# A change to a kernel

A Trainium2 kernel in raw Bass. Each change is traced through the code before it is run; then its result is given, and at the end why.

## The inputs

From the reference program:

~~~python
D_MODEL = 1024
BATCH = 1
SEQ = 1024
DEPTH = 1
HEAD = 64
RMS_EPS = 1e-6
A_WIDTH = D_MODEL
A_HEADS = A_WIDTH // HEAD
DECAY_LORA = 64
ICL_LORA = 64
GATE_LORA = 128
VRES_LORA = 32
A_COLS = 3 * A_WIDTH + DECAY_LORA + ICL_LORA + GATE_LORA
A_SPLITS = (A_WIDTH, 2 * A_WIDTH, 3 * A_WIDTH, 3 * A_WIDTH + DECAY_LORA, 3 * A_WIDTH + DECAY_LORA + ICL_LORA)
GN_EPS = 64e-5
DILATION_GROUPS = ((128, 1), (512, 4), (2048, 16))
B_HEADS_PER_GROUP = 4
B_HEADS = B_HEADS_PER_GROUP * len(DILATION_GROUPS)
B_WIDTH = B_HEADS * HEAD
B_OUT = B_HEADS_PER_GROUP * HEAD
B_COLS = 3 * B_WIDTH
DIL_BLOCK = 128
ROPE_THETA = 10000.0
C_WIDTH = D_MODEL
C_GROUPS = 8
C_CHUNK = 128
C_COLS = 2 * C_WIDTH
LN_EPS = 1e-5
N_BRANCHES = 3
GATE_COLS = N_BRANCHES * D_MODEL
IN_COLS = A_COLS + B_COLS + C_COLS + GATE_COLS
IN_SPLITS = (A_COLS, A_COLS + B_COLS, A_COLS + B_COLS + C_COLS)
N_GROUPS = 4
EXPERTS_PER_GROUP = 8
N_EXPERTS = N_GROUPS * EXPERTS_PER_GROUP
TOP_K = 2
~~~

The reference program's inputs, by name, type and shape:

~~~text
x: float32 [1, 1024, 1024]
norm_mix: float32 [1, 1024]
w_in: float32 [1, 1024, 10752]
mu_a: float32 [1, 3328]
w_decay0: float32 [1, 1024]
w_decay2: float32 [1, 64, 1024]
a0: float32 [1, 1024]
a2: float32 [1, 64, 1024]
g2: float32 [1, 128, 1024]
k_k: float32 [1, 1024]
k_a: float32 [1, 1024]
r_k: float32 [1, 16, 64]
lnx_w: float32 [1, 1024]
lnx_b: float32 [1, 1024]
vres_mu: float32 [0, 32]
vres_w1: float32 [0, 1024, 32]
vres_w2: float32 [0, 32, 1024]
vres_b: float32 [0, 1024]
sgu_ln_w: float32 [1, 1024]
sgu_ln_b: float32 [1, 1024]
sgu_ws: float32 [1, 8, 128, 128]
sgu_bs: float32 [1, 8, 128]
gate_b: float32 [1, 3, 1024]
w_pa: float32 [1, 1024, 1024]
w_pb: float32 [1, 256, 1024]
w_pc: float32 [1, 1024, 1024]
w_out: float32 [1, 1024, 1024]
norm_ffn: float32 [1, 1024]
router_grp: float32 [1, 1024, 4]
router_grp_b: float32 [1, 4]
router_exp: float32 [1, 1024, 32]
router_exp_b: float32 [1, 32]
moe_w1: float32 [1, 32, 1024, 512]
moe_w3: float32 [1, 32, 1024, 512]
moe_w2: float32 [1, 32, 512, 1024]
norm_final: float32 [1024]
~~~

## The kernel

This version passes the check below. Parts that the changes do not touch are left out, as marked.

~~~python
from contextlib import ExitStack
import concourse.bass as bass
from concourse import mybir
import numpy as np
F32 = mybir.dt.float32
I32 = mybir.dt.int32
U32 = mybir.dt.uint32
U8 = mybir.dt.uint8
ALU = mybir.AluOpType
ACT = mybir.ActivationFunctionType
AX = mybir.AxisListType
ds = bass.ds
P = 128
T = 1024
D = 1024
KT = D // P
NT = T // P
HALF = 512
HEAD = 64
A_WIDTH = D
PAIRS = A_WIDTH // P
# ... lines 22 to 33 left out
WIDE_UNITS = (*range(LEAD_UNITS), LAST_WINDOW, SIDE_UNITS - 1)
# ... lines 35 to 38 left out
A_COLS = 3 * A_WIDTH + 256
# ... lines 40 to 43 left out
C_WIDTH = D
IN_COLS = A_COLS + B_COLS + 2 * C_WIDTH + 3 * D
COL_B = A_COLS
# ... lines 47 to 52 left out
N_GROUPS = 4
PER_GROUP = 8
N_EXPERTS = N_GROUPS * PER_GROUP
FF = D // 2
SLOTS = P
HALF_SLOTS = SLOTS // 2
STATIC_EXPERTS = (0, 2, 1)
STATIC_HALVES = 2
STATIC = len(STATIC_EXPERTS)
TOP = STATIC
WHOLE = 13
SMALL = N_EXPERTS - WHOLE
UNITS = WHOLE - STATIC_HALVES // 2 + (SMALL + 1) // 2
# ... lines 66 to 68 left out
RING = 10
# ... lines 70 to 75 left out
def unit_order():
# ... lines 77 to 84 left out
    first = [(tuple(range(STATIC_HALVES)), 0)] + [((r,), r - shared) for r in range(STATIC_HALVES, STATIC)]
# ... lines 86 to 91 left out
ROWS = {}
# ... lines 93 to 97 left out
N_ROWS = _n
# ... lines 99 to 146 left out
class Steps:
    def __init__(self, sem, names, lead):
        self.sem, self.names, self.lead, self.seen = sem, names, lead, 0
    def start(self, engine):
        engine.sem_inc(self.sem, self.lead * len(self.names))
# ... lines 152 to 155 left out
    def after(self, name, i=0):
        return (i + self.lead) * len(self.names) + self.names.index(name) + 1
class Kit:
    def __init__(self, nc, tag, ctx, cleared_later=None):
        self.nc, self.tag, self.ctx, self.cleared_later = nc, tag, ctx, cleared_later
    def sb(self, name, shape, dt=F32):
        return self.ctx.enter_context(self.nc.sbuf_tensor(f"{self.tag}_{name}", shape, dt))
    def ps(self, name, shape, dt=F32):
        return self.ctx.enter_context(self.nc.psum_tensor(f"{self.tag}_{name}", shape, dt))
    def sem(self, name):
        if self.cleared_later is not None:
            self.cleared_later.append(self.nc.alloc_semaphore(f"{self.tag}_{name}"))
            return self.cleared_later[-1]
        return self.ctx.enter_context(self.nc.semaphore(f"{self.tag}_{name}"))
    def steps(self, name, names, lead=1):
        return Steps(self.sem(name), names, lead)
def weight_columns(w, col, n):
    return w[:, ds(col, n)].rearrange("(k p) n -> p k n", p=P)
def norm_block(nc, k, x, table_rows, ident_d, hT, table, ident, xt, diag, junk, stat, warm, blank, rows, pp, next_loads, next_clears, next_products):
# ... lines 175 to 182 left out
    mean, rstd, scaled, moved = (k.sem(f"norm_{n}") for n in ("mean", "rstd", "scaled", "hT"))
    turned = k.sem("norm_turned")
    prow = pp[:, 4, 0:N_ROWS]
    def bank2(b):
        return pp[:, b:b + 2, :].rearrange("p a n -> p (a n)")
    with nc.Block() as block:
# ... lines 189 to 198 left out
        def _(act):
            act.dma_start(rows, table_rows).then_inc(rows_in, 16)
            act.dma_start(ident[:, :], ident_d).then_inc(ident_in, 16)
# ... lines 202 to 220 left out
        def _(dve):
# ... lines 222 to 226 left out
            def scale(t):
                dve.wait_ge(squares, t + 1)
                dve.tensor_scalar(stat[:, t, 1:2], stat[:, t, 0:1], 1.0 / D, RMS_EPS, ALU.mult, ALU.add).then_inc(mean, 1)
# ... lines 230 to 236 left out
                dve.tensor_scalar(diag[t % 2], ident[:, :], stat[:, t, 2:3], None, ALU.mult).then_inc(scaled, 1)
# ... lines 238 to 240 left out
            dve.tensor_copy(table[:, :], prow).then_inc(table_ok, 1)
# ... lines 242 to 247 left out
        def _(pe):
# ... lines 249 to 253 left out
            pe.transpose(prow, rows, ident[0:N_ROWS, 0:N_ROWS]).then_inc(table_t, 1)
            for t in range(NT):
# ... lines 256 to 258 left out
                for kt in range(KT):
                    mm = pe.matmul(bank2(2 * (t % 2))[:, kt * P:(kt + 1) * P], xt[t][:, kt * P:(kt + 1) * P], diag[t % 2],
                                   start=True, stop=True)
                mm.then_inc(turned, 1)
                if t * P > HALF:
                    if t == HALF // P + 1:
# ... lines 265 to 271 stand in the diff
        J = NCH // 2
        NG = 2
        GJ = J // NG
        M = 2 * J
        GM = M // NG
        one_bd = spare_w[:, 0, :]
        below = k.sb("below", [P, CH + 1])
        strict, upto = below[:, 0:CH], below[:, 1:CH + 1]
        fold = spare_w[:, 1, 0:CH]
        lfold = k.sb("lfold", [P, 2, CH])
# ... lines 282 to 289 stand in the diff
        kx, v, icl, pw, pinv, kk, sq, Y, y_out = (
            k.sb(n, [P, T]) for n in ("k", "v", "icl", "pw", "pinv", "kk", "sq", "Y", "y_out"))
        sig, Bh, Kh, cs = pinv, kk, sq, pw
        bonus = [k.sb(f"bonus{u}", [P, T]) for u in range(2)]
# ... lines 294 to 301 left out
        Sf = k.sb("Sf", [P, 2, CH])
        gb = k.sb("gb", [P, GRID, GRID])
        tb = k.sb("tb", [P, GRID, GRID])
# ... lines 305 to 311 stand in the diff
        vmean = k.sb("vmean", [P, M])
        side_z = {n: k.sb(f"side_z{n}", [P, HALF]) for n in ("x", "e1", "e2")}
        scr = LY[:, :, :, :, :].rearrange("p c y j n -> p (c y j n)")
        pp = k.ps("pp", [P, 8, HALF])
        const_in = k.sem("const_in")
        lora_w_in = k.sem("lora_w_in")
        cleared = k.sem("cleared")
        lora_mm = k.sem("lora_mm")
        lora_act = k.sem("lora_act")
        lora_dve = k.sem("lora_dve")
        omp_set = k.sem("omp_set")
# ... lines 323 to 344 left out
        PM = sems("pe", "w a v kk rk g var gram turn Z0 X4 T4 N4 X5 N5 UT ER LY S Y")
        PA = sems("act", "k r v sig icl sq P Pinv root yroot yq TT Z0 U LY")
        PV = sems("dve", "kadd kk cs ka kf radd rk2 vadd kmax rp kn kt pl Kh rt at b bt Bh bonus G UP step nb "
                         "Xf TN N5 diag E RH S0 Sf Y vm vc Yv Yp Yn Yl Yb Yg")
        mu = ROWS["mu_a"][0]
        first = ROWS["w_decay0"][0]
# ... lines 351 to 356 left out
        def bank2(b):
            return pp[:, b:b + 2, :].rearrange("p a n -> p (a n)")
# ... lines 359 to 424 left out
        def corner(u, tile, lower):
            if u == FREE_TILES:
                return wt[tile][:, HK * lower:HK * lower + HK, :]
            return raw_of(u)[:, HK * lower:HK * lower + HK, tile * P:(tile + 1) * P]
# ... lines 429 to 431 left out
        def raw_landed(engine, u):
            if u == FREE_TILES:
                engine.wait_ge(free_in, 32)
            else:
                engine.wait_ge(side_w_in[u == 1], 16 if u == 1 else 16 * (u + (u == 0) - (u > FREE_TILES)))
# ... lines 437 to 440 left out
        def projection(sp, j, p):
            sp.dma_start(wt[j], weight_columns(w_in, j * A_WIDTH + p * P, P)).then_inc(wt_in[j], 16)
# ... lines 443 to 446 left out
        def side_weights(sp, u):
            sp.dma_start(raw_of(u), weight_columns(w_in, side_place(u)[0], 2 * P)).then_inc(side_w_in[u == 1], 16)
        def first_loads(sp):
            sp.dma_start(side_raw[:, :, :], weight_columns(w_in, 3 * A_WIDTH, 2 * P)).then_inc(lora_w_in, 16)
# ... lines 451 to 481 left out
        def _(sp):
# ... lines 483 to 485 left out
            sp.wait_ge(pair_mm, pair_product(0, "M1"))
            sp.wait_ge(pair_sums, 4)
            projection(sp, 2, 0)
            def next_side(u):
                sp.wait_ge(side_mm, side_product({2: 0, FREE_TILES + 1: LAST_WINDOW}.get(u, u - 1), "M4") + 1)
                side_weights(sp, u)
            def free_tiles():
                sp.wait_ge(pair_mm, pair_product(PAIRS - 1, "M4"))
                sp.wait_ge(PM["v"], 2 * PAIRS)
                for tile in range(2):
                    col = side_place(FREE_TILES)[0] + tile * P
                    sp.dma_start(wt[tile], weight_columns(w_in, col, P)).then_inc(free_in, 16)
            for p in range(PAIRS):
                if p + 1 == PAIRS:
                    free_tiles()
                if p + 1 < PAIRS:
# ... lines 502 to 505 left out
                    sp.wait_ge(pair_mm, pair_product(p, "M4"))
# ... lines 507 to 517 left out
                sp.dma_start(gb[:, :, :], blocks_g[:, :, :]).then_inc(diag_in, 16)
                if p + 1 < PAIRS:
                    sp.wait_ge(pair_mm, pair_product(p + 1, "M1"))
# ... lines 521 to 523 left out
                sp.dma_start(blocks_t[:, :, :], tb[:, :, :]).then_inc(inv_out, 16)
                sp.wait_ge(PV["nb"], p + 1)
                sp.dma_start(blocks_n[:, :, :], nb[:, :, :]).then_inc(inv_out, 16)
                sp.wait_ge(inv_out, 32 * p + 32)
                sp.wait_ge(blank, 2 * p + 2)
                for src, place in ((blocks_t, inverse), (blocks_n, inverse_turned)):
# ... lines 530 to 533 left out
                if p >= 1:
                    sp.wait_ge(PM["g"], 2 * p)
                    lora(sp, 2, p)
                    sp.wait_ge(PV["Yg"], 2 * p)
                    sp.dma_start(ya_d[(p - 1) * P:p * P, :], y_out[:, :]).then_inc(y_stored, 16)
                for g in range(NG):
# ... lines 540 to 545 stand in the diff
                sp.wait_ge(side_stored[n], 16 * count * SIDE_UNITS)
            sp.wait_ge(y_stored, 16 * PAIRS)
            sp.wait_ge(w0_in, 16)
        @block.tensor
        def _(pe):
            def project(bank, w, h):
                for kt in range(KT):
                    mm = pe.matmul(pp[:, bank, :], w[:, kt, :], hT[:, kt, h * HALF:(h + 1) * HALF],
# ... lines 554 to 560 left out
            B11, B21, B22 = hT[:, 0:HK, 0:HALF], hT[:, HK:KT, 0:HALF], hT[:, HK:KT, HALF:T]
# ... lines 562 to 565 left out
            def ready(u, name):
# ... lines 567 to 603 left out
                if name == "M1" and u == LAST_WINDOW:
                    pe.wait_ge(PV["Yg"], 2 * PAIRS - 4)
# ... lines 606 to 633 left out
            def paired(p, name):
# ... lines 635 to 637 left out
                if name == "M2":
# ... lines 639 to 641 left out
                    if p >= 3:
                        pe.wait_ge(PV["Yg"], 2 * p - 4)
# ... lines 644 to 684 left out
            def project_v(p, h):
# ... lines 686 to 690 left out
                project(V_BANK[h], wt[2], h).then_inc(PM["v"], 1)
# ... lines 692 to 699 left out
            def lora_g(p, banks=(5, 6)):
# ... lines 701 to 703 left out
                elif p + 1 < PAIRS:
                    pe.wait_ge(PV["Yg"], 2 * p)
                for h in range(2):
                    across(banks[h], lw[:, 2, :], lo[:, 1, :], h).then_inc(PM["g"], 1)
            def sum_var(p, banks=(0, 1)):
# ... lines 709 to 711 left out
                if p + 1 == PAIRS:
                    pe.wait_ge(PV["Yg"], 2 * p)
                head_sums(banks, y_out).then_inc(PM["var"], 1)
# ... lines 715 to 777 left out
            def chunks(p, g):
# ... lines 779 to 811 left out
                t4.then_inc(PM["T4"], 1)
# ... lines 813 to 911 left out
            for p in range(PAIRS):
# ... lines 913 to 918 left out
                if p + 1 < PAIRS:
# ... lines 920 to 927 left out
                    paired(p + 1, "M5")
                    paired(p + 1, "M4")
                    paired(p + 1, "M3")
# ... lines 931 to 940 left out
                    chunks(p, g)
            pe.wait_ge(PV["Y"], 2 * PAIRS)
            lora_g(PAIRS - 1, (0, 3))
# ... lines 944 to 949 stand in the diff
                product, dst = {"x": ("M2", half(kx, 0)), "e1": ("M6", half(kx, 1)), "e2": ("M7", half(r_of(p), 1)),
                                "C21": ("M4", half(r_of(p), 0))}[name]
                act.wait_ge(pair_mm, pair_product(p, product))
# ... lines 953 to 956 left out
                act.activation(dst, pp[:, PAIR_BANK[product], :], ACT.Copy).then_inc(pair_copied, 1)
# ... lines 958 to 967 left out
            def shifted_k(p):
# ... lines 969 to 971 left out
                act.activation(scr[:, 1:T], kx[:, 0:T - 1], ACT.Copy, scale=column(MU_K, p)).then_inc(PA["k"], 1)
            def shifted_r(p):
# ... lines 974 to 976 left out
                act.activation(scr[:, 1:T], r_of(p)[:, 0:T - 1], ACT.Copy, scale=column(MU_R, p)).then_inc(PA["r"], 1)
# ... lines 978 to 1102 left out
            def chunks(p, g):
# ... lines 1104 to 1120 left out
                act.activation(LY[:, :, :, :, :].rearrange("p c y j n -> p (c y j n)"), bank2(2), ACT.Copy).then_inc(PA["LY"], 1)
# ... lines 1122 to 1212 left out
        def _(dve):
            dve.tensor_scalar(lom[:, :], table[:, mu + 24:mu + 26], -1.0, 1.0, ALU.mult, ALU.add).then_inc(lora_dve, 1)
            dve.tensor_scalar(omp[:, :], table[:, first:first + 8 * N_PAIR], -1.0, 1.0, ALU.mult, ALU.add).then_inc(omp_set, 1)
            B11, B12, B21, B22 = (hT[:, HK * lower:HK * lower + HK, h * HALF:(h + 1) * HALF] for lower in range(2) for h in range(2))
# ... lines 1217 to 1227 left out
            def pair_add(p, name):
                product, copy, dst = {"C11": ("M1", "x", half(kx, 0)), "C22": ("M5", "e2", half(r_of(p), 1)),
# ... lines 1230 to 1261 left out
            def side_add(u, name):
                dst, product, after = {"C11": ("x", "M2" if u in WIDE_UNITS else "M1", "x"), "F": ("e1", "M5", "e1"),
# ... lines 1264 to 1286 left out
                dve.tensor_scalar(rn[:, :], icl[:, :], column(K_A, p), rest(K_A, p), ALU.mult, ALU.add).then_inc(PV["ka"], 1)
# ... lines 1288 to 1396 left out
            def variance(p):
                dve.wait_ge(PM["var"], p + 1)
                dve.tensor_scalar(y_out[:, :], bank2(0 if p + 1 < PAIRS else 5), 1.0 / HEAD, GN_EPS, ALU.mult, ALU.add).then_inc(PV["Yv"], 1)
# ... lines 1400 to 1409 left out
            def gated(p):
                dve.wait_ge(PV["Yb"], p + 1)
                for h in range(2):
                    dve.wait_ge(PM["g"], 2 * p + h + 1)
                    dve.tensor_tensor(half(y_out, h), half(Y, h), pp[:, 5 + h if p + 1 < PAIRS else 3 * h, :], ALU.mult).then_inc(PV["Yg"], 1)
# ... lines 1415 to 1432 left out
            def chunks(p, g, other):
# ... lines 1434 to 1446 left out
                dve.wait_ge(PM["T4"], n + 1)
# ... lines 1448 to 1493 left out
                if g == 0 and p:
                    dve.wait_ge(PV["Yb"], p)
                    dve.wait_ge(PV["Yg"], 2 * p)
# ... lines 1497 to 1575 left out
            side_add(SIDE_UNITS - 1, "C22")
            side_add(SIDE_UNITS - 1, "C12")
    nc.clear_and_free_semaphores(marks)
    nc.all_engine_barrier()
# ... lines 1580 to 1586 stand in the diff
        NQK = 2 * B_WIDTH // P
        UNITS_QK = NQK // 2
        HK = KT // 2
        VB = 4
        w = k.sb("w", [P, 2, KT, P])
        wv = k.sb("wv", [P, KT, B_OUT])
        causal = k.sb("causal", [P, P])
        vb = [k.sb(f"vb{u}", [P, C_WIDTH])[:, :] for u in range(2)] + [rows[:, u, :] for u in range(2)]
        t2, cos, sin, lnw, lnb = (rows[:, i, :] for i in range(2, 7))
        tmp, wsT, bias = (rows[:, i, :].rearrange("p (g n) -> p g n", g=GROUPS) for i in range(7, 10))
        st = [k.sb(f"st{u}", [P, 2, 6]) for u in range(2)]
        ag = [k.sb(f"ag{u}", [P, 2]) for u in range(2)]
        rs = [k.sb(f"rs{u}", [P, 1]) for u in range(2)]
        pp = k.ps("pp", [P, 8, HALF])
        w_s = [k.sem(f"w_s{u}") for u in range(4)]
        wv_s = [k.sem(f"wv_s{g}") for g in range(3)]
        const_in = k.sem("const_in")
        ln_in = k.sem("ln_in")
# ... lines 1605 to 1611 stand in the diff
        values_mm = k.sem("values_mm")
        values_out = k.sem("values_out")
        zero = cos
        zero_set = k.sem("zero_set")
        zeros_out = k.sem("zeros_out")
        ws_mm = k.sem("ws_mm")
# ... lines 1618 to 1622 left out
        V = {n: k.sem(f"dve_{n}") for n in ("sin", "cos", "rot", "stats", "mean", "eps", "rstd", "norm", "w", "b", "bias", "out")}
        marks = {}
        block = ctx.enter_context(nc.Block())
# ... lines 1626 to 1632 stand in the diff
            return pp[:, b:b + 2, :].rearrange("p a n -> p (a n)")
# ... lines 1634 to 1653 stand in the diff
            def op(ins, name):
                count[0] += 1
                marks[name] = count[0]
                ins.then_inc(sums, 1)
            def after(name):
                dve.wait_ge(sums, marks[name])
            def weight_sums(q):
                a, b = 2 * q, 2 * q + 1
                s1, s2, s3, s4 = Ss[q % 2]
                weights_landed(dve, a)
                weights_landed(dve, b)
                if q >= 2:
                    dve.wait_ge(mm_done, product(q - 2, "M7"))
                op(dve.tensor_tensor(s1, corner(b, 0), corner(b, 1), ALU.add), f"S1{q}")
                op(dve.tensor_tensor(s3, corner(a, 0), corner(b, 0), ALU.subtract), f"S3{q}")
# ... lines 1669 to 1672 left out
            def rotary(n):
# ... lines 1674 to 1677 left out
                dve.tensor_tensor(QK[:, n, :], QK[:, n, :], cos[:, :], ALU.mult).then_inc(V["cos"], 1)
                dve.wait_ge(V["sin"], n + 1)
                dve.wait_ge(V["cos"], n + 1)
                dve.tensor_tensor(QK[:, n, :], QK[:, n, :], t2[:, :], ALU.add).then_inc(V["rot"], 1)
            def normalise(t):
# ... lines 1683 to 1690 left out
                if t == 0:
                    dve.wait_ge(const_in, 48)
                    dve.wait_ge(ws_mm, 1)
                    dve.tensor_tensor(wsT[:, :, :], bank2(6).rearrange("p (g n) -> p g n", g=GROUPS),
                                      causal[:, :].unsqueeze(1).to_broadcast([P, GROUPS, P]), ALU.mult).then_inc(ws_ok, 1)
# ... lines 1696 to 1699 left out
                dve.tensor_scalar(x, x, ag[u][:, 0:1], rs[u][:, 0:1], ALU.subtract,
# ... lines 1701 to 1705 left out
            def gate(t):
                if t == 0:
                    dve.wait_ge(u_act, GROUPS)
                dve.wait_ge(mixed, t + 1)
                if t >= 1:
                    dve.wait_ge(V["out"], t)
                dve.tensor_tensor(tmp[:, :, :], bank2(6).rearrange("p (g n) -> p g n", g=GROUPS), bias[:, :, :],
                                  ALU.add).then_inc(V["bias"], 1)
# ... lines 1714 to 1726 stand in the diff
                dve.wait_ge(mm_done, product(q, "M2"))
                op(dve.tensor_tensor(QK[:, a, columns(0)], m, bank(q, "M2"), ALU.add), f"C11{q}")
                if 1 <= q <= VB:
                    normalise(q - 1)
                dve.wait_ge(mm_done, product(q, "M6"))
                op(dve.tensor_tensor(QK[:, a, columns(1)], m, bank(q, "M6"), ALU.add), f"E1{q}")
# ... lines 1733 to 1736 left out
                dve.wait_ge(mm_done, product(q, "M7"))
                after(f"E1{q}")
                op(dve.tensor_tensor(QK[:, b, columns(0)], QK[:, a, columns(1)], bank(q, "M7"), ALU.add), f"E2{q}")
                op(dve.tensor_tensor(QK[:, a, columns(1)], QK[:, a, columns(1)], bank(q, "M5"), ALU.add), f"F{q}")
                after(f"E2{q}")
                op(dve.tensor_tensor(QK[:, b, columns(1)], QK[:, b, columns(0)], bank(q, "M5"), ALU.add), f"C22{q}")
                after(f"F{q}")
                op(dve.tensor_tensor(QK[:, a, columns(1)], QK[:, a, columns(1)], bank(q, "M3"), ALU.add), f"C12{q}")
                after(f"C22{q}")
                dve.wait_ge(mm_done, product(q, "M4"))
                op(dve.tensor_tensor(QK[:, b, columns(0)], QK[:, b, columns(0)], bank(q, "M4"), ALU.add), f"C21{q}")
# ... lines 1748 to 1757 left out
        def _(sp):
            def weights(n):
                sp.dma_start(tiles[n % 4], weight_columns(w_in, COL_B + n * P, P)).then_inc(w_s[n % 4], 16)
            def value_weights(dst, g):
# ... lines 1762 to 1768 stand in the diff
                sp.dma_start(dst, cd[src]).then_inc(const_in, 16)
            for t in range(VB):
                value_rows(t)
            for dst, src in ((lnw[:, :], ln_w), (lnb[:, :], ln_b), (bias[:, :, :].rearrange("p g t -> p (g t)"), bs)):
                sp.dma_start(dst, src.partition_broadcast(P)).then_inc(ln_in, 16)
            def swap(n):
                if n:
                    sp.wait_ge(V["rot"], n)
                for a in range(4):
                    b = a ^ 1
                    sp.dma_start(t2[32 * a:32 * a + 32, :], QK[32 * b:32 * b + 32, n, :]).then_inc(swapped, 16)
            for q in range(UNITS_QK):
                sp.wait_ge(sums, marks[f"C12{q}"])
                swap(2 * q)
                sp.wait_ge(mm_done, product(q, "M4"))
# ... lines 1784 to 1788 left out
                else:
                    for h in range(2):
                        sp.dma_start(yC[:, 4 * h:4 * h + 4, :], z_u[h * HALF:(h + 1) * HALF, :].rearrange("(k p) t -> p k t", p=P)).then_inc(u_in[h], 16)
                    value_weights(wv[:, :, :], 1)
                sp.wait_ge(sums, marks[f"C21{q}"])
                swap(2 * q + 1)
            sp.dma_start(w0, weight_columns(w_pc, 0, P)).then_inc(w0_in, 16)
            for t in range(VB, NT):
# ... lines 1797 to 1803 left out
                for b in range((t - VB) * share, (t - VB + 1) * share):
                    sp.dma_start(y_extra[b * SLOTS:(b + 1) * SLOTS, :], zero).then_inc(zeros_out, 16)
            sp.wait_ge(zeros_out, 16 * MAX_EXTRA)
            sp.wait_ge(w0_in, 32)
        @block.gpsimd
        def _(pool):
            pool.wait_ge(V["rot"], NQK)
            pool.memset(zero, 0.0).then_inc(zero_set, 1)
# ... lines 1812 to 1821 stand in the diff
                for c in range(HK):
                    mm = pe.matmul(bank(q, name), left[:, c, :], right[:, c, :], start=c == 0, stop=c == HK - 1)
                mm.then_inc(mm_done, 1)
            def mix(t):
# ... lines 1826 to 1830 left out
                for g in range(GROUPS):
                    mm = pe.matmul(bank2(6)[:, g * P:(g + 1) * P], vb[t % VB][:, g * P:(g + 1) * P], wsT[:, g, :],
                                   start=True, stop=True)
                mm.then_inc(mixed, 1)
            def values(n):
                g = n // 8
                name = ("M2", "M6", "M7", "M5", "M3", "M4")[n % QKV_BANKS]
                if n % 8 == 0:
                    pe.wait_ge(wv_s[g], 16)
                if n < QKV_BANKS:
                    pe.wait_ge(sums, marks[f"{QKV_LAST_READ[name]}{UNITS_QK - 1}"])
                else:
                    pe.wait_ge(values_out, n - QKV_BANKS + 1)
                src = wv[:, :, :] if g == 1 else pair_values()
                for kt in range(KT):
                    mm = pe.matmul(bank(UNITS_QK - 1, name)[:, 0:B_OUT], tile_tokens(hT[:, kt, :], n), src[:, kt, :],
                                   start=kt == 0, stop=kt == KT - 1)
                mm.then_inc(values_mm, 1)
# ... lines 1849 to 1875 stand in the diff
                    mix((n - 4) // 2)
        @block.scalar
        def _(act):
# ... lines 1879 to 1881 left out
            def gelu_channel(kt):
                act.wait_ge(u_in[kt // 4], 16)
                act.activation(yC[:, kt, :], yC[:, kt, :], ACT.Gelu).then_inc(u_act, 1)
# ... lines 1885 to 1887 left out
            for q in range(UNITS_QK):
                act.wait_ge(mm_done, product(q, "M1"))
                if q >= 2:
                    act.wait_ge(sums, marks[f"E1{q - 2}"])
                act.activation(m1[q % 2], bank(q, "M1"), ACT.Copy).then_inc(m1_s, 1)
# ... lines 1893 to 1895 left out
            for n in range(24):
                act.wait_ge(values_mm, n + 1)
                name = ("M2", "M6", "M7", "M5", "M3", "M4")[n % QKV_BANKS]
                act.activation(VS[:, n, :], bank(UNITS_QK - 1, name)[:, 0:B_OUT], ACT.Copy).then_inc(values_out, 1)
# ... lines 1900 to 1922 left out
def attention_tiles():
    tiles = []
    for group, first, count, windows, blk in SEGMENTS:
        tiles += [(group, first + i, windows, blk) for i in range(max(count, 1))]
    return tiles
def phase_attend(nc, cd, scratch, z_gate, w_pc, ya_d, QK, VS, ident, table, yA, yB, yC, mT, w_pa, w_pb, wp0, wp0_in, w0_in):
    with ExitStack() as ctx:
# ... lines 1930 to 1947 left out
        pp = k.ps("pp", [P, 8, HALF])
# ... lines 1949 to 1959 left out
        PV = k.sem("weighted")
# ... lines 1961 to 1994 left out
        def _(sp):
            sp.dma_start(mask_two[:, :], cd["mask_two"]).then_inc(const_in, 16)
            sp.dma_start(mask_pair[:, :], cd["mask_pair"]).then_inc(const_in, 16)
            def weights(kt):
                sp.dma_start(wp[kt % 2][:, :, :], weight_columns(w_pc, kt * P, P)).then_inc(wp_in[kt % 2], 16)
# ... lines 2000 to 2004 left out
            for r in range(ROUNDS):
# ... lines 2006 to 2010 left out
                if 2 <= r < 6:
                    part = slice(2 * (r - 2), 2 * (r - 1))
                    sp.dma_start(yA[:, part, :], ya_d.rearrange("(k p) t -> p k t", p=P)[:, part, :]).then_inc(ya_in, 16)
# ... lines 2014 to 2025 left out
            sp.dma_start(wp0[:, 0:KT, :], weight_columns(w_pa, 0, P)).then_inc(wp0_in, 16)
            sp.dma_start(wp0[:, KT:, :], weight_columns(w_pb, 0, P)).then_inc(wp0_in, 16)
# ... lines 2028 to 2030 left out
        def _(pe):
            def quarters():
                for n in range(2 * KT):
                    kt, h = n // 2, n % 2
                    for quarter in range(4):
                        if quarter == 0:
                            if h == 0 and kt:
                                pe.wait_ge(wp_in[kt % 2], 16 * ((kt + 1) // 2))
                            elif h == 0:
                                pe.wait_ge(w0_in, 32)
# ... lines 2041 to 2198 left out
def phase_merge(nc, z_gates, w_pa, w_pb, yA, yB, table, mT, w_out, wo, wo_in, wp0, wp0_in, spare):
    with ExitStack() as ctx:
        k = Kit(nc, "merge", ctx)
        Q = KT // 2
        HK = KT // 2
        zg = [k.sb(f"zg{u}", [P, 2, T]) for u in range(2)]
        wp = [wp0] + [k.sb(f"wp{u}", [P, KT + 2, P]) for u in range(1, 4)]
        T1, T2, T3, T4 = (spare[:, i // 2, (i % 2) * HK * HALF:(i % 2 + 1) * HK * HALF].rearrange("p (k n) -> p k n", k=HK) for i in range(4))
# ... lines 2207 to 2209 left out
        pp = k.ps("pp", [P, 8, HALF])
        w_s = [wp0_in] + [k.sem(f"w_s{u}") for u in range(1, 4)]
        g_s = [k.sem(f"g_s{u}") for u in range(2)]
        mm_done = k.sem("products")
# ... lines 2214 to 2218 left out
        marks = {}
        def product(q, name):
            return len(MERGE_ORDER) * q + MERGE_ORDER.index(name) + 1
        def bank(q, name):
            return pp[:, (product(q, name) - 1) % 8, :]
        def corner(kt, lower):
            return wp[kt % 4][:, HK * lower:HK * lower + HK, :]
        def columns(h):
            return slice(h * HALF, (h + 1) * HALF)
        B11, B12, B21, B22 = (yA[:, HK * lower:HK * lower + HK, columns(h)] for lower in range(2) for h in range(2))
# ... lines 2229 to 2231 left out
            def op(ins, name):
                count[0] += 1
                marks[name] = count[0]
                ins.then_inc(V, 1)
            def after(name):
                dve.wait_ge(V, marks[name])
# ... lines 2238 to 2269 left out
            op(dve.tensor_tensor(T1, B12, B11, ALU.subtract), "T1")
            weight_sums(0)
            after("T1")
            op(dve.tensor_tensor(T2, B22, T1, ALU.subtract), "T2")
            op(dve.tensor_tensor(T3, B22, B12, ALU.subtract), "T3")
            after("T2")
            op(dve.tensor_tensor(T4, B21, T2, ALU.subtract), "T4")
# ... lines 2277 to 2282 left out
                op(dve.tensor_tensor(e3[u], m1[u], bank(q, "M2"), ALU.add), f"C11{q}")
# ... lines 2284 to 2288 left out
                op(dve.tensor_tensor(e1[u], m1[u], bank(q, "M6"), ALU.add), f"E1{q}")
# ... lines 2290 to 2294 left out
                op(dve.tensor_tensor(e3[u], e1[u], bank(q, "M7"), ALU.add), f"E2{q}")
                after(f"E2{q}")
                op(dve.tensor_tensor(e1[u], e1[u], bank(q, "M5"), ALU.add), f"F{q}")
                op(dve.tensor_tensor(m1[u], e3[u], bank(q, "M5"), ALU.add), f"C22{q}")
                after(f"F{q}")
                op(dve.tensor_tensor(e1[u], e1[u], bank(q, "M3"), ALU.add), f"C12{q}")
# ... lines 2301 to 2308 left out
                op(dve.tensor_tensor(e3[u], e3[u], bank(q, "M4"), ALU.add), f"C21{q}")
# ... lines 2310 to 2340 left out
        def _(pe):
# ... lines 2342 to 2346 left out
            def multiply(q, name, left, right):
                out = claim(q, name)
                for c in range(HK):
                    mm = pe.matmul(out, left[:, c, :], right[:, c, :], start=c == 0, stop=c == HK - 1)
                mm.then_inc(mm_done, 1)
# ... lines 2352 to 2394 left out
def phase_out(nc, x, wr_g, wr_e, rb_g, rb_e, norm_ffn, cd, mT, wo, wo_in, free, ident, x2_d, h2_d, nf,
              slot_u, wts, unit_i, extra_i, tok_u, moe):
    with ExitStack() as ctx:
# ... lines 2398 to 2420 left out
        pp = moe["pp"]
# ... lines 2422 to 2430 left out
        first = k.sem("first")
# ... lines 2432 to 2435 left out
        marks, step = moe["marks"], moe["step"]
# ... lines 2437 to 2440 left out
        def bank2(b):
            return pp[:, b:b + 2, :].rearrange("p a n -> p (a n)")
# ... lines 2443 to 2516 left out
            link(dve.tensor_copy(tok_u[:, 0:2], pp[:, 0:2, 0:1].rearrange("p b o -> p (b o)")), "first")
# ... lines 2518 to 2632 left out
def phase_experts(nc, moe, w_d, h2_d, y_d, x2_d, x2, nf, ident, tok_u, unit_i, extra_i, slot_u, wts, norm_final, out, spare):
    with ExitStack() as ctx:
# ... lines 2635 to 2643 left out
        pp = moe["pp"]
# ... lines 2645 to 2650 left out
        ex, sums = k.sb("ex", [P, NT, N_GROUPS + 1]), k.sb("sums", [P, NT, 3])
# ... lines 2652 to 2658 left out
        C, marks, step = moe["routed"], moe["marks"], moe["step"]
        ids_set, placed, ranked, exps = (k.sem(n) for n in ("ids_set", "placed", "ranked", "exps"))
        xg, x_s, ring, w_s = moe["xg"], moe["x_s"], moe["ring"], moe["w_s"]
# ... lines 2662 to 2685 left out
        def bank2(b):
            return pp[:, b:b + 2, :].rearrange("p a n -> p (a n)")
# ... lines 2688 to 2893 left out
        def _(pool):
# ... lines 2895 to 2907 left out
            def body(i):
                pool.wait_ge(M.sem, M.after("turn", i - 1))
                pool.tensor_copy(ix[:, :], tok_u[:, ds(i + UNITS, 1)]).then_inc(Q.mark("ix"), 1)
                pool.wait_ge(Q.sem, Q.after("ix", i))
                pool.sem_inc(more_go, 1)
                pool.indirect_dma_start(xg[0][:, :], None, h2_d, bass.IndirectOffsetOnAxis(ap=ix[:, :], axis=0)).then_inc(more_x, 16)
# ... lines 2914 to 2924 left out
        def _(pe):
            def turn(n):
                pe.wait_ge(x_s[n % 2], 16 * (n // 2) + 16)
# ... lines 2928 to 2949 left out
            def lower(n):
# ... lines 2951 to 2963 left out
            def spin(n):
                pe.wait_ge(w_s[0], 16)
# ... lines 2966 to 3034 left out
        def _(act):
# ... lines 3036 to 3038 left out
            for n in range(N + 1):
# ... lines 3040 to 3044 left out
                if n:
# ... lines 3046 to 3049 left out
                    act.activation(yo[u][:, :], bank2(6), ACT.Copy).then_inc(copied, 1)
                    act.wait_ge(copied, m + 1)
                    act.dma_start(y_d[BLOCK_OF[m] * SLOTS:(BLOCK_OF[m] + 1) * SLOTS, :], yo[u][:, :]).then_inc(y_s[u], 16)
            A.start(act)
            act.sem_inc(more_y, 16)
            def body(i):
                act.wait_ge(hid_s, N)
                act.wait_ge(y_s[0], 16 * ((N + 1) // 2))
                act.wait_ge(M.sem, M.after("w1", i))
# ... lines 3059 to 3062 left out
                act.activation(yo[0][:, :], bank2(6), ACT.Copy).then_inc(A.mark("y"), 1)
                act.wait_ge(A.sem, A.after("y", i))
                act.dma_start(y_d[ds((i + UNITS) * SLOTS, SLOTS), :], yo[0][:, :]).then_inc(more_y, 16)
            each(act, body)
            for t in range(NT):
                if t in PE_TILES:
                    act.wait_ge(summed, PE_TILES.index(t) + 1)
# ... lines 3070 to 3077 left out
def program(nc, d, c, out):
    with ExitStack() as ctx:
        k = Kit(nc, "main", ctx)
        ident = k.sb("ident", [P, P])
        table = k.sb("table", [P, N_ROWS])
# ... lines 3083 to 3085 left out
        tok_u = k.sb("tok_u", [P, UNITS + MAX_EXTRA], U32)
        unit_i = k.sb("unit_i", [P, 1], I32)
        nf = k.sb("nf", [P, KT])
        with ExitStack() as mixers:
# ... lines 3090 to 3119 stand in the diff
                moe["LG"], moe["g8"], moe["e8"] = (kw.sb(name, [P, NT, n]) for name, n in (("LG", 40), ("g8", 8), ("e8", 8)))
                moe["chosen"] = kw.sb("chosen", [P, 3, NT, N_EXPERTS])
                moe["pp"], moe["routed"], moe["marks"], moe["step"] = kw.ps("pp", [P, 8, HALF]), kw.sem("routed"), {}, [0]
                moe["pos"] = moe["pp"][:, 7, 0:NT * N_EXPERTS].rearrange("p (t e) -> p t e", t=NT)
                moe["tot_col"] = moe["pp"][0:N_EXPERTS, 2, 0:N_EXPERTS]
                moe["tot"] = moe["pp"][:, 4, HALF - N_EXPERTS:HALF]
                def fetch(engine, i):
                    w, rank = expert_loads()[0][i]
                    assert rank < STATIC
                    dst = ring[i].rearrange("p (k n) -> p k n", k=KT if w != "w2" else FF // P)
                    engine.dma_start(dst, w_d[w][STATIC_EXPERTS[rank]].rearrange("(p k) n -> p k n", p=P)).then_inc(moe["w_s"][i], 16)
                moe["fetch"] = fetch
                phase_out(nc, d["x"], d["router_grp"], d["router_exp"], d["router_grp_b"], d["router_exp_b"], d["norm_ffn"], c,
                          mT, wo, wo_in, yAB, ident, d["x2"], d["h2"], nf, slot_u, wts, unit_i, extra_i, tok_u, moe)
                phase_experts(nc, moe, w_d, d["h2"], d["y"], d["x2"], mT, nf, ident, tok_u, unit_i, extra_i, slot_u, wts, d["norm_final"], out,
# ... lines 3135 to 3163 left out
~~~

## The check

Each version is built for the chip and then run in the instruction-level simulator with its race detector on. The run must end, and the outputs must be finite and agree with the reference within bounds. A version can fail by a data race, a semaphore race, a deadlock, NaN or inf, wrong values, a read of memory that it has not written, or a refusal by the build. The simulator fills memory that was never written with NaN and refuses most reads of bytes that still belong to an earlier tile.

## Change 1, to the kernel above

~~~diff
--- before.py
+++ after.py
@@ -265,7 +265,7 @@
                         pe.wait_ge(moved, HALF // P)
                         pe.wait_ge(table_ok, 1)
                     next_products(pe, t - HALF // P - 1)
-def phase_rwkv(nc, x, table_rows, w_in, w_decay2, a2, g2, cd, hT, table, ident, ya_d, z_channel, z_token, blocks_g, blocks_t, blocks_n, w0, spare_w, w0_in):
+def phase_rwkv(nc, x, table_rows, w_in, w_decay2, a2, g2, cd, hT, table, ident, ya_d, z_channel, z_token, blocks_g, blocks_t, blocks_n, w0, spare_w, w0_in, w1, w1_in, qkv_mm, TS):
     marks = []
     with ExitStack() as ctx:
         k = Kit(nc, "rwkv", ctx, marks)
@@ -282,8 +282,7 @@
         running = k.sb("running", [P, T], U8)
         lo = k.sb("lo", [P, 2, T])
         lom = k.sb("lom", [P, 2])
-        wt_kv = k.sb("wt_kv", [P, KT, P])
-        wt = (w0, wt_kv[:, :, :], wt_kv[:, :, :])
+        wt = (w0, w1[:, :, :], w1[:, :, :])
         lw = k.sb("lw", [P, 3, P])
         omp = k.sb("omp", [P, 8 * N_PAIR])
         RA = k.sb("RA", [P, 3, T])
@@ -305,7 +304,6 @@
         nb = k.sb("nb", [P, GRID, GRID])
         prod = Xf[:, :, :].rearrange("p m n -> p (m n)")[:, 0:GRID * GRID]
         HK = KT // 2
-        TS = k.sb("TS", [P, 4, HK, HALF])
         T1, T2, T3, T4 = (TS[:, i, :, :] for i in range(4))
         side_raw = k.sb("side_raw", [P, KT, 2 * P])
         side_sum = k.sb("side_sum", [P, 3, HK, P])
@@ -540,6 +538,7 @@
                     next_side(stage_unit(p, g) + 1)
             sp.wait_ge(side_mm, side_product(FREE_TILES, "M4") + 1)
             sp.dma_start(w0, weight_columns(w_in, COL_B, P)).then_inc(w0_in, 16)
+            sp.dma_start(w1[:, :, :], weight_columns(w_in, COL_B + P, P)).then_inc(w1_in, 16)
             sp.wait_ge(PV["Yg"], 2 * PAIRS)
             sp.dma_start(ya_d[(PAIRS - 1) * P:PAIRS * P, :], y_out[:, :]).then_inc(y_stored, 16)
             for n, count in (("x", 2), ("e1", 1), ("e2", 1)):
@@ -944,6 +943,12 @@
             side(4)
             sum_var(PAIRS - 1, (5, 6))
             side(4 * SIDE_STEPS - 4)
+            pe.wait_ge(w0_in, 16)
+            pe.wait_ge(PV["Yg"], 2 * PAIRS)
+            for name, rows in (("M1", B11), ("M2", B21)):
+                for c in range(HK):
+                    mm = pe.matmul(pp[:, QKV_ORDER.index(name), :], w0[:, HK * (name == "M2") + c, :], rows[:, c, :], start=c == 0, stop=c == HK - 1)
+                mm.then_inc(qkv_mm, 1)
         @block.scalar
         def _(act):
             def pair_copy_to(p, name):
@@ -1580,7 +1585,8 @@
 QKV_ORDER = ["M1", "M2", "M5", "M6", "M3", "M7", "M4"]
 QKV_LAST_READ = {"M1": "M1", "M2": "C11", "M5": "C22", "M6": "E1", "M3": "C12", "M7": "E2", "M4": "C21"}
 QKV_BANKS = 6
-def phase_qkv(nc, w_in, w_pc, w0, w0_in, z_u, z_v, ws, bs, ln_w, ln_b, cd, hT, ident, QK, VS, yC, y_extra, rows):
+QKV_FIRST = ["M1", "M2", "M4", "M5", "M6", "M3", "M7"]
+def phase_qkv(nc, w_in, w_pc, w0, w0_in, z_u, z_v, ws, bs, ln_w, ln_b, cd, hT, ident, QK, VS, yC, y_extra, rows, w1, w1_in, mm_done, token_sums):
     with ExitStack() as ctx:
         k = Kit(nc, "qkv", ctx)
         GROUPS = C_WIDTH // P
@@ -1605,7 +1611,6 @@
         ws_in = k.sem("ws_in")
         v_in = [k.sem(f"v_in{u}") for u in range(VB)]
         u_in = [k.sem(f"u_in{h}") for h in range(2)]
-        mm_done = k.sem("products")
         sums = k.sem("sums")
         m1_s = k.sem("m1_copied")
         swapped = k.sem("swapped")
@@ -1626,7 +1631,7 @@
         free = VS[:, :, :].rearrange("p t n -> p (t n)")
         Ss = [[free[:, (4 * u + i) * HALF:(4 * u + i + 1) * HALF].rearrange("p (k n) -> p k n", k=HK) for i in range(4)] for u in range(2)]
         m1 = [free[:, (8 + u) * HALF:(9 + u) * HALF] for u in range(2)]
-        T1, T2, T3, T4 = (yC[:, 2 * i:2 * i + 2, :].rearrange("p a n -> p (a n)").rearrange("p (k n) -> p k n", k=HK) for i in range(4))
+        T1, T2, T3, T4 = (token_sums[:, i, :, :] for i in range(4))
         tiles = [w[:, 0, :, :], w[:, 1, :, :]] + [wv[:, :, :].rearrange("p k n -> p (k n)")[:, u * KT * P:(u + 1) * KT * P]
                                                   .rearrange("p (k n) -> p k n", k=KT) for u in range(2)]
         def bank2(b):
@@ -1634,20 +1639,22 @@
         def pair_values():
             return w[:, :, :, :].rearrange("p a k n -> p (a k n)").rearrange("p (k n) -> p k n", n=B_OUT)
         def product(q, name):
-            return len(QKV_ORDER) * q + QKV_ORDER.index(name) + 1
+            return len(QKV_ORDER) * q + (QKV_ORDER if q else QKV_FIRST).index(name) + 1
         def bank(q, name):
-            return pp[:, (product(q, name) - 1) % QKV_BANKS, :]
+            if (q, name) == (0, "M4"):
+                return pp[:, QKV_BANKS, :]
+            return pp[:, (len(QKV_ORDER) * q + QKV_ORDER.index(name)) % QKV_BANKS, :]
         def corner(n, lower):
-            tile = tiles[n % 4] if n else w0
+            tile = tiles[n % 4] if n > 1 else (w0, w1)[n]
             return tile[:, HK * lower:HK * lower + HK, :]
         def columns(h):
             return slice(h * HALF, (h + 1) * HALF)
         def weights_landed(engine, n):
-            if n:
-                engine.wait_ge(w_s[n % 4], 16 * (n // 4) + (16 if n % 4 else 0))
+            if n > 1:
+                engine.wait_ge(w_s[n % 4], 16 * (n // 4) + (16 if n % 4 > 1 else 0))
             else:
-                engine.wait_ge(w0_in, 16)
-        B11, B12, B21, B22 = (hT[:, HK * lower:HK * lower + HK, columns(h)] for lower in range(2) for h in range(2))
+                engine.wait_ge((w0_in, w1_in)[n], 16)
+        B11, B21, B22 = hT[:, 0:HK, columns(0)], hT[:, HK:KT, columns(0)], hT[:, HK:KT, columns(1)]
         @block.vector
         def _(dve):
             count = [0]
@@ -1714,13 +1721,7 @@
                 dve.wait_ge(V["bias"], t + 1)
                 y = yC[:, :, t * P:(t + 1) * P]
                 dve.tensor_tensor(y, tmp[:, :, :], y, ALU.mult).then_inc(V["out"], 1)
-            op(dve.tensor_tensor(T1, B12, B11, ALU.subtract), "T1")
             weight_sums(0)
-            after("T1")
-            op(dve.tensor_tensor(T2, B22, T1, ALU.subtract), "T2")
-            op(dve.tensor_tensor(T3, B22, B12, ALU.subtract), "T3")
-            after("T2")
-            op(dve.tensor_tensor(T4, B21, T2, ALU.subtract), "T4")
             for q in range(UNITS_QK):
                 a, b, m = 2 * q, 2 * q + 1, m1[q % 2]
                 dve.wait_ge(m1_s, q + 1)
@@ -1762,7 +1763,7 @@
                 sp.dma_start(dst, weight_columns(w_in, COL_B + 2 * B_WIDTH + g * B_OUT, B_OUT)).then_inc(wv_s[g], 16)
             def value_rows(t):
                 sp.dma_start(vb[t % VB], z_v[t * P:(t + 1) * P, :]).then_inc(v_in[t % VB], 16)
-            for n in range(1, 4):
+            for n in range(2, 4):
                 weights(n)
             sp.dma_start(tmp[:, :, :], ws.rearrange("g t s -> t g s")).then_inc(ws_in, 16)
             for dst, src in ((cos, "rope_cos"), (sin, "rope_sin"), (causal[:, :], "causal")):
@@ -1812,10 +1813,10 @@
         @block.tensor
         def _(pe):
             def multiply(q, name, left, right):
-                n = product(q, name) - 1 - QKV_BANKS
-                if n >= 0:
+                n = len(QKV_ORDER) * q + QKV_ORDER.index(name) - QKV_BANKS
+                if n >= 0 and (q, name) != (0, "M4"):
                     read = QKV_LAST_READ[QKV_ORDER[n % len(QKV_ORDER)]]
-                    if read == "M1":
+                    if read == "M1" or n == QKV_BANKS:
                         pe.wait_ge(m1_s, n // len(QKV_ORDER) + 1)
                     else:
                         pe.wait_ge(sums, marks[f"{read}{n // len(QKV_ORDER)}"])
@@ -1849,27 +1850,29 @@
             for q in range(UNITS_QK):
                 a, b = 2 * q, 2 * q + 1
                 s1, s2, s3, s4 = Ss[q % 2]
-                weights_landed(pe, a)
-                multiply(q, "M1", corner(a, 0), B11)
-                multiply(q, "M2", corner(a, 1), B21)
+                if q:
+                    weights_landed(pe, a)
+                    multiply(q, "M1", corner(a, 0), B11)
+                    multiply(q, "M2", corner(a, 1), B21)
+                else:
+                    weights_landed(pe, b)
+                    multiply(q, "M4", corner(b, 1), T4)
+                if q == 1:
+                    pe.wait_ge(ws_in, 16)
+                    pe.wait_ge(sums, marks["C210"])
+                    for g in range(GROUPS):
+                        mm = pe.transpose(bank2(6)[:, g * P:(g + 1) * P], tmp[:, g, :], ident[:, :])
+                    mm.then_inc(ws_mm, 1)
                 pe.wait_ge(sums, marks[f"S1{q}"])
-                pe.wait_ge(sums, marks["T1"])
                 multiply(q, "M5", s1, T1)
                 pe.wait_ge(sums, marks[f"S2{q}"])
-                pe.wait_ge(sums, marks["T2"])
                 multiply(q, "M6", s2, T2)
                 pe.wait_ge(sums, marks[f"S4{q}"])
                 multiply(q, "M3", s4, B22)
-                pe.wait_ge(sums, marks["T3"])
                 multiply(q, "M7", s3, T3)
-                pe.wait_ge(sums, marks["T4"])
-                weights_landed(pe, b)
-                multiply(q, "M4", corner(b, 1), T4)
-                if q == 0:
-                    pe.wait_ge(ws_in, 16)
-                    for g in range(GROUPS):
-                        mm = pe.transpose(bank2(6)[:, g * P:(g + 1) * P], tmp[:, g, :], ident[:, :])
-                    mm.then_inc(ws_mm, 1)
+                if q:
+                    weights_landed(pe, b)
+                    multiply(q, "M4", corner(b, 1), T4)
             for n in range(24):
                 values(n)
                 if n >= 4 and n % 2 == 0 and (n - 4) // 2 < NT:
@@ -3090,30 +3093,33 @@
             k = Kit(nc, "mix", mixers)
             hT = k.sb("hT", [P, KT, T])
             wp0, wp0_in, w0_in = k.sb("wp0", [P, KT + 2, P]), k.sem("wp0_in"), k.sem("w0_in")
+            w1, w1_in, qkv_mm = k.sb("w1", [P, KT, P]), k.sem("w1_in"), k.sem("qkv_products")
+            yC = k.sb("yC", [P, C_WIDTH // P, T])
+            token_sums = yC[:, :, :].rearrange("p a n -> p (a n)").rearrange("p (i k n) -> p i k n", i=4, n=HALF)
             phase_rwkv(nc, d["x"], d["rows"], d["w_in"], d["w_decay2"], d["a2"], d["g2"], c, hT, table, ident, d["ya"],
-                       d["z_channel"], d["z_token"], d["blocks_g"], d["blocks_t"], d["blocks_n"], wp0[:, 0:KT, :], wp0[:, KT:, :], w0_in)
+                       d["z_channel"], d["z_token"], d["blocks_g"], d["blocks_t"], d["blocks_n"], wp0[:, 0:KT, :], wp0[:, KT:, :], w0_in, w1, w1_in, qkv_mm, token_sums)
             yAB = k.sb("yAB", [P, PAIRS + B_OUT // P, T])
             with ExitStack() as attention:
                 ka = Kit(nc, "att", attention)
                 QK = ka.sb("QK", [P, 2 * B_WIDTH // P, T])
                 VS = ka.sb("VS", [P, 24, B_OUT])
-                yC = ka.sb("yC", [P, C_WIDTH // P, T])
                 phase_qkv(nc, d["w_in"], d["w_pc"], wp0[:, 0:KT, :], w0_in, d["z_channel"][3 * D:, :], d["z_token"], d["sgu_ws"], d["sgu_bs"], d["sgu_ln_w"], d["sgu_ln_b"],
-                          c, hT, ident, QK, VS, yC, d["y"][UNITS * SLOTS:, :], yAB)
+                          c, hT, ident, QK, VS, yC, d["y"][UNITS * SLOTS:, :], yAB, w1, w1_in, qkv_mm, token_sums)
                 mT, yA, yB = hT, yAB[:, 0:PAIRS, :], yAB[:, PAIRS:, :]
                 phase_attend(nc, c, d["attn"], d["z_channel"][2 * D:3 * D, :], d["w_pc"], d["ya"], QK, VS, ident, table, yA, yB, yC, mT, d["w_pa"], d["w_pb"], wp0, wp0_in, w0_in)
             with ExitStack() as weights:
                 kw = Kit(nc, "moe", weights)
-                own_ring = kw.sb("ring", [P, RING - 4, KT * FF])
-                ring = [own_ring[:, s, :] for s in range(RING - 4)]
+                own_ring = kw.sb("ring", [P, RING - 6, KT * FF])
+                ring = [own_ring[:, s, :] for s in range(RING - 6)]
+                ring += [yC[:, 4 * s:4 * s + 4, :].rearrange("p k n -> p (k n)") for s in range(2)]
                 ring += [mT[:, 4 * s:4 * s + 4, :].rearrange("p k n -> p (k n)") for s in range(2)]
                 ring += [yAB[:, 4 * s:4 * s + 4, :].rearrange("p k n -> p (k n)") for s in range(2)]
-                wo = own_ring[:, 4:6, :].rearrange("p s (k n) -> p (s k) n", n=D)
+                wo = yC[:, :, :]
                 wo_in = kw.sem("wo_in")
                 phase_merge(nc, d["z_channel"], d["w_pa"], d["w_pb"], yA, yB, table, mT, d["w_out"], wo, wo_in, wp0, wp0_in, own_ring[:, 0:4, :])
                 w_d = {"w1": d["moe_w1"], "w3": d["moe_w3"], "w2": d["moe_w2"]}
                 moe = {"ring": ring, "extra_i": extra_i, "w_s": [kw.sem(f"w_s{s}") for s in range(RING)],
-                       "x_s": [kw.sem(f"x_s{u}") for u in range(2)], "xg": [kw.sb(f"xg{u}", [P, D]) for u in range(2)]}
+                       "x_s": [kw.sem(f"x_s{u}") for u in range(2)], "xg": [w1[:, :, :].rearrange("p k n -> p (k n)"), kw.sb("xg1", [P, D])[:, :]]}
                 moe["lists"] = {name: kw.sb(name, [P, ROUTE_TABLES[name]])
                                 for name in ("extra_ids", "expert_ids", "thresholds", "block_start", "slot_back", "token_ids", "ones", "rank_key", "rank_col")}
                 moe["ones"] = moe["lists"]["ones"]
~~~

### Trace

1. Hunks in order.
 - `phase_rwkv` takes `w1, w1_in, qkv_mm, TS`. `wt_kv` and the local `TS` go, so `wt[1]` and `wt[2]` become `w1`.
 - SP loads `w1` from column `COL_B + P`, incrementing `w1_in`.
 - PE in rwkv adds M1 and M2 of QK unit 0 into `pp` banks 0 and 1, incrementing `qkv_mm`.
 - `QKV_FIRST` is new and `product` uses it for q = 0. M4 of unit 0 moves to bank 6. `mm_done` is now `qkv_mm`.
 - T1 to T4 in qkv become `token_sums`, and their DVE operations go. Tile 1 becomes `w1`.
 - PE in qkv skips M1 and M2 at q = 0, runs M4 first, and moves the `ws` transposes to q = 1.
 - `program` allocates `w1` and `yC` in the mix scope. The ring loses two own slots and takes `yC`; `wo` becomes `yC`; `xg[0]` becomes `w1`.

2. Product counts. Rwkv raises `qkv_mm` to 2. `QKV_FIRST` gives M4 = 3, M5 = 4, M6 = 5, M3 = 6, M7 = 7, and PE issues M4, M5, M6, M3, M7 at q = 0. The counts agree. For q = 1, M1 is 8 and M2 is 9, then M5 10, M6 11, M3 12, M7 13, M4 14. On q = 0 the DVE waits for 2 (C11), 5 (E1), 7 (E2) and 3 (C21). Once 7 is reached, M5 and M3 are also done.

3. Bank reuse.
 - Unit 0 uses banks 0 to 5 and 6.
 - Unit 1 M1: n = 1, bank 1, waits C110. M2: n = 2, bank 2, waits C220. M5: bank 3, E10. M6: bank 4, C120. M3: bank 5, E20.
 - Unit 1 M7: index 12, n = 6, bank 0. The previous holder is now M1 of unit 0, read by ACT, and `read == "M1" or n == QKV_BANKS` gives `m1_s` ≥ 1, which is right.
 - Unit 1 M4: n = 7, bank 1, waits `m1_s` ≥ 2.
 - The last unit, q = 5, keeps the old formula.

4. Could the moved transposes deadlock or overwrite bank 6? At q = 1 PE issues M1 and M2, then waits `marks["C210"]`, the DVE read of bank 6. DVE reaches `normalise(0)` in unit 1 only after finishing unit 0, so C210 has already been issued. `ws_mm` then arrives. No cycle.

5. Weight semaphores. Tile 1 has no `w_s[1]` load for n = 1, so n = 5 is the first there: 16·1 + 0 = 16. For n = 2 the wait is 16, n = 6 gives 32, n = 9 gives 32. `w0_in` at 16 stands until the `w_pc` load takes it to 32. `w1_in` is waited for by both DVE and PE in `weights_landed`. Rwkv does not wait for it at its end, but the readers do.

6. Is the `w1` load ordered after the readers of `wt[1]` and `wt[2]`? `free_tiles` waits for `PM["v"]` at 2·PAIRS before refilling `wt[1]`. The new load stands after `side_mm` passes `side_product(FREE_TILES, "M4") + 1`, and the corner code reads `wt[tile]` for that unit. The full side order is left out, so whether M4 is its last product cannot be confirmed here; the same condition lets `next_side` overwrite a unit's weights.

7. New PE products in rwkv. Bank 0 was last written by `lora_g(PAIRS - 1, (0, 3))` and read by `gated`; PE waits `PV["Yg"]` ≥ 16. Bank 1 may have side-unit readers whose bank table is left out, so this stays open. PE also waits `w0_in` ≥ 16.

8. Who writes banks 0 and 1 under the name that qkv reads? Rwkv writes its own `pp`, from `k.ps("pp", [P, 8, HALF])`, which is released at the end of the phase. Qkv allocates another `pp` and ACT reads `bank(0, "M1")`, then DVE reads `bank(0, "M2")`. No instruction writes these banks through the new tensor first. The addresses coincide, since each tensor takes all eight banks, but the check refuses a read of bytes that still belong to an earlier tile. By contrast, phase_out and phase_experts share one `moe["pp"]`. This is a second-stage fault, possibly G, if the kernel builds.

9. Token sums. `TS` views `yC`: 8·1024 = 8192 elements, and i, k, n = 4, 4, 512 is also 8192, so the shape fits. `yC` is first reloaded by the `u_in` DMAs, after `product(q, "M4")` of a late unit, when M4 is last. The T values come from rwkv under the same underlying tensor.

10. SBUF space. Rwkv itself loses 4096 + 32768 and the mix scope gains the same, so that phase is neutral. In qkv, however, `yC` was already live and `w1` is not offset: `w = k.sb("w", [P, 2, KT, P])` keeps its full size. The question is whether 4096 bytes more fit. Bytes per partition live in phase_qkv, all fp32:
 - hT 32768; wp0 10·128·4 = 5120; w1 4096; yC 32768. Sum 74752.
 - yAB (8 + 2)·4096 = 40960. Sum 115712.
 - QK 12·4096 = 49152; VS 24·256·4 = 24576. Sum 189440.
 - w 8192; wv 8·256·4 = 8192; causal 512. Sum 206336.
 - vb two own tiles 8192. Sum 214528.
 - st 96, ag 16, rs 8. Sum 214648.
 - ident 512. Sum 215160, before table, nf, tok_u, unit_i and the unprinted tensors.

11. The limit. The Trainium skill's SBUF page gives 224 KiB active per partition less 16 KiB of DMA-descriptor scratch, so 208 KiB = 212992 bytes. The new total exceeds it by at least 2168 bytes. The old total was 215160 − 4096 = 211064 plus small tables, which fits with under 2 KiB to spare. That agrees with the passing code and with its habit of lending `rows` to `vb`.

12. Phase_merge as a cross-check: hT 32768, wp0 5120, w1 4096, yC 32768, yAB 40960, own ring 4·16384 = 65536, zg 16384, three wp tiles 15360. The sum is 212992 exactly, and ident's 512 already goes over. Before, without `w1`, it was 208896 plus small tensors, and fitted. The `xg[0]` saving comes only after merge, so it helps neither phase.

13. Weighing. The counts, the bank reuse and the transposes hold. The PSUM handover under a new tensor name is a serious risk, but it is met only in the simulator. The space overrun is met while the kernel is built, on every schedule, in phase_qkv, and again in merge. The forecast is that the build refuses the kernel for lack of SBUF. The residual doubt is whether the builder's exact usable size is 208 KiB.

Verdict before the run: the build refuses it (chance of passing: 12 in 100).

### Result

The version read memory that it had not written, or went out of bounds.

~~~text
RuntimeError: Attempt to read data for psum tensor qkv_pp (id: 2) accessed memory that's potentially conflicting with
  - rwkv_pp (line 164, 
~~~

## Trying a fix

Step 8 found this fault. The message's `qkv_pp` is the tensor from which `phase_qkv` reads banks 0 and 1; `rwkv_pp` is the one in which the new M1 and M2 stand. Both phases need one tensor, released before `phase_attend` claims its eight banks.

~~~diff
--- before.py
+++ after.py
@@ -266,5 +266,5 @@
                         pe.wait_ge(table_ok, 1)
                     next_products(pe, t - HALF // P - 1)
-def phase_rwkv(nc, x, table_rows, w_in, w_decay2, a2, g2, cd, hT, table, ident, ya_d, z_channel, z_token, blocks_g, blocks_t, blocks_n, w0, spare_w, w0_in, w1, w1_in, qkv_mm, TS):
+def phase_rwkv(nc, x, table_rows, w_in, w_decay2, a2, g2, cd, hT, table, ident, ya_d, z_channel, z_token, blocks_g, blocks_t, blocks_n, w0, spare_w, w0_in, w1, w1_in, qkv_mm, TS, pp):
     marks = []
     with ExitStack() as ctx:
@@ -311,5 +311,4 @@
         side_z = {n: k.sb(f"side_z{n}", [P, HALF]) for n in ("x", "e1", "e2")}
         scr = LY[:, :, :, :, :].rearrange("p c y j n -> p (c y j n)")
-        pp = k.ps("pp", [P, 8, HALF])
         const_in = k.sem("const_in")
         lora_w_in = k.sem("lora_w_in")
@@ -1587,5 +1586,5 @@
 QKV_BANKS = 6
 QKV_FIRST = ["M1", "M2", "M4", "M5", "M6", "M3", "M7"]
-def phase_qkv(nc, w_in, w_pc, w0, w0_in, z_u, z_v, ws, bs, ln_w, ln_b, cd, hT, ident, QK, VS, yC, y_extra, rows, w1, w1_in, mm_done, token_sums):
+def phase_qkv(nc, w_in, w_pc, w0, w0_in, z_u, z_v, ws, bs, ln_w, ln_b, cd, hT, ident, QK, VS, yC, y_extra, rows, w1, w1_in, mm_done, token_sums, pp):
     with ExitStack() as ctx:
         k = Kit(nc, "qkv", ctx)
@@ -1604,5 +1603,4 @@
         ag = [k.sb(f"ag{u}", [P, 2]) for u in range(2)]
         rs = [k.sb(f"rs{u}", [P, 1]) for u in range(2)]
-        pp = k.ps("pp", [P, 8, HALF])
         w_s = [k.sem(f"w_s{u}") for u in range(4)]
         wv_s = [k.sem(f"wv_s{g}") for g in range(3)]
@@ -3097,6 +3095,8 @@
             yC = k.sb("yC", [P, C_WIDTH // P, T])
             token_sums = yC[:, :, :].rearrange("p a n -> p (a n)").rearrange("p (i k n) -> p i k n", i=4, n=HALF)
+            banks = ExitStack()
+            pp = Kit(nc, "mix", banks).ps("pp", [P, 8, HALF])
             phase_rwkv(nc, d["x"], d["rows"], d["w_in"], d["w_decay2"], d["a2"], d["g2"], c, hT, table, ident, d["ya"],
-                       d["z_channel"], d["z_token"], d["blocks_g"], d["blocks_t"], d["blocks_n"], wp0[:, 0:KT, :], wp0[:, KT:, :], w0_in, w1, w1_in, qkv_mm, token_sums)
+                       d["z_channel"], d["z_token"], d["blocks_g"], d["blocks_t"], d["blocks_n"], wp0[:, 0:KT, :], wp0[:, KT:, :], w0_in, w1, w1_in, qkv_mm, token_sums, pp)
             yAB = k.sb("yAB", [P, PAIRS + B_OUT // P, T])
             with ExitStack() as attention:
@@ -3105,5 +3105,6 @@
                 VS = ka.sb("VS", [P, 24, B_OUT])
                 phase_qkv(nc, d["w_in"], d["w_pc"], wp0[:, 0:KT, :], w0_in, d["z_channel"][3 * D:, :], d["z_token"], d["sgu_ws"], d["sgu_bs"], d["sgu_ln_w"], d["sgu_ln_b"],
-                          c, hT, ident, QK, VS, yC, d["y"][UNITS * SLOTS:, :], yAB, w1, w1_in, qkv_mm, token_sums)
+                          c, hT, ident, QK, VS, yC, d["y"][UNITS * SLOTS:, :], yAB, w1, w1_in, qkv_mm, token_sums, pp)
+                banks.close()
                 mT, yA, yB = hT, yAB[:, 0:PAIRS, :], yAB[:, PAIRS:, :]
                 phase_attend(nc, c, d["attn"], d["z_channel"][2 * D:3 * D, :], d["w_pc"], d["ya"], QK, VS, ident, table, yA, yB, yC, mT, d["w_pa"], d["w_pb"], wp0, wp0_in, w0_in)
~~~

The M1 and M2 results are now written and read through one PSUM tensor, so the refused read becomes an ordinary one. It is released after `phase_qkv`, while younger SBUF tensors stay live, which only matters if the two memories share one release order. SBUF totals do not change. Unprinted readers of bank 1 and everything after the first qkv read remain unproven, so a hidden second fault is the larger risk. Chance of passing: 77 in 100.

The patched version passed the check.

The pass confirms that one `pp`, held from `phase_rwkv` through `phase_qkv`, closes the fault; closing `banks` while younger SBUF tensors stay live was accepted too. The patch removes the ownership fault that the check reports, adds no wait and gives up nothing of the change. Both tensors took all eight banks, so the printed instructions, their PSUM addresses and their waits are the same as before: the patch quiets the check and does not change what a chip would do. The patched version was not run on a chip. No other handover of this kind shows in the printed lines: `phase_out` and `phase_experts` already share `moe["pp"]`.

## Why change 1 failed

The deciding rule is the stated check, which refuses a read of bytes that still belong to an earlier tile. Before the change both allocations stood too, but qkv's PE wrote each bank before it was read. On a chip the failing read would likely have found the right sums (not run): the addresses coincide, the count orders the read, and the PSUM page says nothing resets data.

The trace in hindsight. Step 8 had the cause, down to `bank(0, "M1")`, but called it "a second-stage fault, possibly G, if the kernel builds". Steps 10 to 13 put a build refusal ahead of it.

The printed sums recount correctly: 215160 bytes in qkv and 212992 before `ident` in merge. What failed was step 11's limit. It took the SBUF page's "≈208 KiB usable" as an exact 212992 that the builder enforces. The message comes from a read during the run, so the kernel was built, and the patched version passes with the same SBUF allocations. Both sums lie below the 229376 active bytes, so the runs do not bear out a further 16 KiB reserve for this kernel.

Step 11 also counted the old total's fit as support, although fitting under a limit does not show where the limit lies. The code prints no SBUF limit, while the two `k.ps` lines and the skipped writes were printed, and the check names such a read. Since both versions were built, step 13's space fault is in neither of them.

To carry over. When a result computed in one phase is handed to the next through PSUM or SBUF, check that both phases use the same allocated tensor: equal addresses and a correct semaphore count do not satisfy this checker. An approximate capacity should not outrank a traced ownership fault.
